# A change to a kernel

A Trainium2 kernel in Tile. Each change is traced through the code before it is run; then its result is given, and at the end why.

## The inputs

From the reference program:

~~~python
D_MODEL = 1024
BATCH = 1
SEQ = 256
DEPTH = 2
N_MIXERS = 2
N_SELF_HEADS = 12
N_MEM_HEADS = 4
HEAD_DIM = 64
SELF_WIDTH = N_SELF_HEADS * HEAD_DIM
MEM_WIDTH = N_MEM_HEADS * HEAD_DIM
MIX_WIDTH = SELF_WIDTH + MEM_WIDTH
N_MEM = 256
D_FF = -(-8 * D_MODEL // (3 * 256)) * 256
FOX_Q_BLOCK = 128
MOBA_BLOCK = 256
MOBA_TOPK = 3
MOBA_Q_CHUNK = 32
N_FOX_LAYERS = (DEPTH + 1) // 2
N_MOBA_LAYERS = DEPTH // 2
FOX_PROJ = 3 * SELF_WIDTH + N_SELF_HEADS + MEM_WIDTH
MOBA_PROJ = 3 * SELF_WIDTH + MEM_WIDTH
NEG = -1e30
RMS_EPS = 1e-6
DEPTH_2 = 1
CHUNK = 64
Q_BLOCK = 128
EPS = 1e-6
MLA_HEADS = 8
QK_NOPE = 64
QK_ROPE = 32
QK_HEAD = QK_NOPE + QK_ROPE
V_HEAD = 64
Q_LORA = 256
KV_LORA = 128
ROPE_THETA = 10000.0
LRU_WIDTH = 1024
LRU_BLOCKS = 8
LRU_BW = LRU_WIDTH // LRU_BLOCKS
CONV_WIDTH = 4
LRU_C = 8.0
PEER_HEADS = 8
N_KEYS = 128
N_EXPERTS = N_KEYS * N_KEYS
PEER_DKEY = 256
PEER_HALF = PEER_DKEY // 2
PEER_TOPK = 16
TOKEN_BLOCK = 128
_drawn_inputs = setup_inputs
def setup_inputs(seed=0):
    out = dict(first_inputs(seed))
    for name, value in second_inputs(seed + 1).items():
        if name != "x":
            out[name + "_2"] = value
    return out
def setup_inputs(seed=0):
    import zlib
    import numpy as np
    out = dict(_drawn_inputs(seed))
    spreads = {}
    factors = {'norm_mix': 3.374,
     'norm_mem': 8.0,
     'b_ada_2': 2.693,
     'norm1_g_2': 8.0,
     'q_a_norm_g_2': 8.0,
     'kv_a_norm_g_2': 8.0,
     'q_norm_g_2': 8.0,
     'k_norm_g_2': 8.0,
     'conv_b_2': 5.206,
     'b_rg_2': 30.474,
     'b_ig_2': 21.498,
     'norm2_g_2': 44.634}
    for name, (base, spread) in spreads.items():
        noise = np.random.default_rng([zlib.crc32(name.encode()), seed]).standard_normal(out[name].shape)
        drawn = base * np.exp(spread * noise) if base else spread * noise
        out[name] = __import__('jax').numpy.asarray(drawn.astype(out[name].dtype))
    for name, factor in factors.items():
        out[name] = (out[name] * factor).astype(out[name].dtype)
    return out
~~~

## The kernel

This version passes the check below. Parts that the changes do not touch are left out, as marked.

~~~python
import math
from contextlib import ExitStack
import concourse.bass as bass
import concourse.tile as tile
from concourse import mybir
from concourse._compat import with_exitstack
F32 = mybir.dt.float32
F32R = mybir.dt.float32r
I32 = mybir.dt.int32
U32 = mybir.dt.uint32
AF = mybir.ActivationFunctionType
OP = mybir.AluOpType
AX = mybir.AxisListType
D = 1024
KC = 8
T = 256
FF = 2816
NF = FF // 128
EPS = 1e-6
MASKED = 1e30
# ... lines 21 to 26 stand in the diff
        plan.append((key, ap, split))
    ada = iter(range(48))
    def add_ada(n):
        for j in [j for _, j in zip(range(n), ada)]:
            add(("ada", j), a["w_ada"][j], False)
    for i in range(2):
# ... lines 33 to 40 left out
        for b in range(2):
            add(("qm", i, b), a["w_qm"][i, b])
# ... lines 43 to 58 stand in the diff
    for n in range(8):
        add(("lx", n), a["w_lx"][n])
# ... lines 61 to 69 left out
    for n in range(8):
# ... lines 71 to 79 stand in the diff
        if key[0] == "u":
            add(key, a["expert_u"][key[1]])
        elif key[0] == "v":
# ... lines 83 to 88 stand in the diff
        if N_FIRST + g < 128:
            order.append(("u", N_FIRST + g))
        order.append(("g", g))
    order += [("u", b) for b in range(N_FIRST + 64, 128)]
# ... lines 93 to 102 left out
        if key[0] in ("lx", "lg", "mg", "query"):
# ... lines 104 to 134 left out
    def take(self, *key):
        j = self.n_taken
        assert self.plan[j][0] == key, (self.plan[j][0], key)
        for k in [k for k in self.raw if k < j and k not in self.held]:
            del self.raw[k]
        self.split_to(j + 1 + AHEAD)
        self.n_taken += 1
        return self.parts.pop(j) if self.plan[j][2] else self.raw[j]
class Net:
    def __init__(self, ctx, tc, a, out):
        self.ctx, self.tc, self.nc, self.a, self.out = ctx, tc, tc.nc, a, out
        self.const = ctx.enter_context(tc.tile_pool(name="const", bufs=1))
        self.pA = ctx.enter_context(tc.tile_pool(name="pA", bufs=4, space=bass.MemoryType.PSUM))
        self.pB = ctx.enter_context(tc.tile_pool(name="pB", bufs=4, space=bass.MemoryType.PSUM))
        self.st = Stream(tc.nc, ctx, tc, weight_plan(a))
        self.small = ctx.enter_context(tc.tile_pool(name="small", bufs=4))
    def psA(self):
        return self.pA.tile([128, 512], F32, tag="a", name="pa")
    def psB(self):
        return self.pB.tile([128, 512], F32, tag="b", name="pb")
    def mm3(self, out, s, m, start, stop):
        mm = self.nc.tensor.matmul
# ... lines 157 to 203 stand in the diff
        return p
    def transpose_chunk(self, src, kc):
        p = self.psB()
        for tt in range(2):
            self.nc.tensor.transpose(p[:, tt * 128:(tt + 1) * 128], src[:, tt, kc * 128:(kc + 1) * 128], self.ident)
        return p[:, :T]
# ... lines 210 to 212 left out
    def split(self, dst, p):
        self.nc.scalar.activation(dst[0], p, AF.Copy)
        self.nc.vector.tensor_tensor(dst[1], p, dst[0], OP.subtract)
    def xT_chunk(self, xt, kc):
        return xt[0][:, kc, :], xt[1][:, kc, :]
    def proj_t(self, p, w, xt, nk=KC, col=0, stride=128, m=128):
        for kc in range(nk):
            s = slice(kc * stride + col, kc * stride + col + m)
            self.mm3(p, (w[0][:, s], w[1][:, s]), (xt[0][:, kc, :], xt[1][:, kc, :]), kc == 0, kc == nk - 1)
    def acc_tok(self, p, w, xt, tt, kc, w0, n, start, stop):
        ts = slice(tt * 128, (tt + 1) * 128)
        self.mm3(p, (xt[0][:, kc, ts], xt[1][:, kc, ts]), (w[0][:, w0:w0 + n], w[1][:, w0:w0 + n]), start, stop)
    def scores(self, qT, kT, causal, bias, extra=None):
# ... lines 226 to 230 left out
        for tt in range(2):
# ... lines 232 to 250 left out
        for tt, (off, nk) in enumerate(R):
            nc.vector.tensor_scalar(P[:, off:off + nk], P[:, off:off + nk], inv[:, tt:tt + 1], None, op0=OP.mult)
        return P, R
    def values(self, state, v, po):
# ... lines 255 to 274 left out
        nc.tensor.matmul(po, v(0), PT[:, 0:T], start=True, stop=False, skip_group_check=True)
        if causal:
# ... lines 277 to 288 stand in the diff
            self.xt_pool = ctx.enter_context(tc.tile_pool(name="xt", bufs=1))
            self.lay = ctx.enter_context(tc.tile_pool(name="lay", bufs=1))
# ... lines 291 to 303 stand in the diff
            nc.gpsimd.affine_select(cm, cm, pattern=[[-1, T]], base=128, channel_multiplier=1,
                                    compare_op=OP.is_ge, fill=MASKED)
            self.causal = cm
            SA = lay.tile([128, 6, T], F32, name="SA")
            MB = lay.tile([128, T], F32, name="MB")
# ... lines 309 to 320 left out
            dist = lay.tile([128, T], F32, name="dist")
            nc.gpsimd.iota(dist, pattern=[[-1, T]], base=128, channel_multiplier=1,
                           allow_small_or_imprecise_dtypes=True)
# ... lines 324 to 341 stand in the diff
    def start_norm(self, g, i):
        xt = self.new_xt()
        for kc in range(KC):
            self.norm_chunk(xt, kc, g, i)
        return xt
    def norm_chunk(self, xt, kc, g, i):
        p = self.transpose_chunk(self.h, kc)
        self.split_scaled(self.xT_chunk(xt, kc), p, g[:, i * 8 + kc:i * 8 + kc + 1])
    def row_stats(self):
        ss = self.small.tile([128, 2], F32, tag="ss", name="ss")
# ... lines 352 to 359 stand in the diff
            self.nc.vector.tensor_scalar(t, p[:, :T], s, None, op0=OP.mult)
            got.append(t)
        return got
    def layer(self, i, xt):
        nc, a, st, lay = self.nc, self.a, self.st, self.lay
# ... lines 365 to 371 left out
        for kc in range(KC):
            w = st.take("v", i, kc)
            for tt in range(2):
                for nb, (w0, n) in enumerate(((0, 512), (512, 256))):
                    self.acc_tok(pv[tt][nb][:, :n], w, xt, tt, kc, w0, n, kc == 0, kc == KC - 1)
            if kc == 0:
# ... lines 378 to 386 stand in the diff
            self.split_scaled(self.xT_chunk(mt, kc), p, self.g_mem[:, i * 8 + kc:i * 8 + kc + 1])
        mkT = lay.tile([128, 2, T], F32, tag="mkT", name="mkT")
        for b in range(2):
            w = st.take("mk", i, b)
# ... lines 391 to 401 left out
        for tt in range(2):
            nc.scalar.copy(MV[:, tt, :], pm[tt][:, :T])
        heads = (lay.tile([128, KC, T], F32R, tag="hdh", name="hdh"), lay.tile([128, KC, T], F32R, tag="hdl", name="hdl"))
        qmT = lay.tile([128, 2, T], F32, tag="qmT", name="qmT")
        waiting = []
        def finish(n):
            while len(waiting) > n:
                waiting.pop(0)()
# ... lines 410 to 420 left out
        for b in range(2):
# ... lines 422 to 426 left out
            for s in range(2):
                rows = slice(s * 64, (s + 1) * 64)
                states.append(self.scores(qmT[rows, b, :], mkT[rows, b, :], False, None))
# ... lines 430 to 436 stand in the diff
            nc.vector.tensor_tensor(kT[:, c, :], p[:, :T], rb, OP.mult)
            w = st.take("q", i, c)
# ... lines 439 to 444 stand in the diff
                hd = 2 * c + s
                rows = slice(s * 64, (s + 1) * 64)
                if i == 0:
                    bias, extra = self.causal, (self.SA[rows, c, :], self.MB[rows])
                else:
                    bias = self.att.tile([128, T], F32, tag="alibi", name="alibi", bufs=2)
                    nc.gpsimd.tensor_scalar(bias, self.dist, 2.0 ** (-8.0 * (hd + 1) / 12), None, op0=OP.mult)
                    extra = None
                states.append(self.scores(qT[rows, c, :], kT[rows, c, :], True, bias, extra))
# ... lines 454 to 482 stand in the diff
                self.proj_t(p[:, T:], st.take("up", i, f), xt2)
                if f == 0:
                    rb, = self.row_bcast(r, 1.0)
                gu = self.ffn.tile([128, 2, T], F32, tag="gu", name="gu")
                nc.vector.tensor_tensor(gu, p.rearrange("p (a t) -> p a t", a=2),
                                        rb[:, None, :].to_broadcast([128, 2, T]), OP.mult)
                sg = self.ffn.tile([128, T], F32, tag="sg", name="sg")
# ... lines 490 to 514 stand in the diff
            if st.n_taken < len(st.plan) and st.plan[st.n_taken][0][0] == "ada":
                j = st.plan[st.n_taken][0][1]
                w = st.take("ada", j)
                nc.vector.tensor_tensor_reduce(out=w, in0=w, in1=self.csb, scale=1.0, scalar=0.0, op0=OP.mult,
                                               op1=OP.add, accum_out=self.mod[:, j:j + 1])
    def fox_bias(self, pf, rb):
# ... lines 521 to 527 stand in the diff
        nc.scalar.activation(e, e, AF.Ln, bias=1.0)
        nc.vector.scalar_tensor_tensor(z, z, 0.0, e, op0=OP.min, op1=OP.subtract)
        nc.vector.tensor_tensor_scan(self.MB[0:12], self.ones12, z, 0.0, op0=OP.mult, op1=OP.add)
        f2 = lay.tile([128, T], F32, name="f2")
# ... lines 532 to 538 left out
    def second_block(self):
        nc, a, tc, st = self.nc, self.a, self.tc, self.st
        with ExitStack() as ctx:
            self.b2 = ctx.enter_context(tc.tile_pool(name="b2", bufs=1))
# ... lines 543 to 550 stand in the diff
        self.experts()
    def mod_columns(self):
        nc, const = self.nc, self.const
        m = self.mod
        nc.vector.tensor_tensor(m, m, self.b_ada, OP.add)
        self.gs1 = const.tile([128, 8], F32, name="gs1")
        nc.vector.scalar_tensor_tensor(self.gs1, m[:, 8:16], 1.0, self.g1_col, op0=OP.add, op1=OP.mult)
        nc.vector.tensor_tensor(self.gs1, self.gs1, self.gf_col, OP.mult)
        self.gs2 = const.tile([128, 8], F32, name="gs2")
        nc.vector.scalar_tensor_tensor(self.gs2, m[:, 32:40], 1.0, self.g2_col, op0=OP.add, op1=OP.mult)
    def gate_rows(self, t, c0):
# ... lines 562 to 569 stand in the diff
        nc.vector.tensor_copy(posf, pos)
        ang = b2.tile([128, 2, 16], F32, name="ang")
        inv = b2.tile([128, 16], F32, name="inv")
        for k, f in enumerate(INV_FREQ):
            nc.gpsimd.memset(inv[:, k:k + 1], f)
        for tt in range(2):
            nc.vector.tensor_scalar(ang[:, tt, :], inv, posf[:, tt:tt + 1], None, op0=OP.mult)
        turns = b2.tile([128, 2, 16], F32, name="turns")
        magic = 1.5 * 2.0 ** 23
        nc.vector.tensor_scalar(turns, ang, 1.0 / (2 * math.pi), None, op0=OP.mult)
        nc.vector.tensor_scalar(turns, turns, magic, None, op0=OP.add)
        nc.vector.tensor_scalar(turns, turns, magic, None, op0=OP.subtract)
# ... lines 582 to 606 stand in the diff
        d = b2.tile([128, 8], F32, name="l_d")
        nc.vector.tensor_scalar(d, e, 2.0, None, op0=OP.add)
        nc.vector.reciprocal(d, d)
        z = b2.tile([128, 8], F32, name="l_z")
        nc.vector.tensor_tensor(z, e, d, OP.mult)
        z2 = b2.tile([128, 8], F32, name="l_z2")
        nc.vector.tensor_tensor(z2, z, z, OP.mult)
        s = b2.tile([128, 8], F32, name="l_s")
        nc.vector.memset(s, 1.0 / 17)
        for k in (15, 13, 11, 9, 7, 5, 3, 1):
            nc.vector.tensor_tensor(s, s, z2, OP.mult)
            nc.vector.tensor_scalar(s, s, 1.0 / k, None, op0=OP.add)
        nc.vector.tensor_tensor(s, s, z, OP.mult)
# ... lines 620 to 658 stand in the diff
        for b in range(4):
            w = st.take("cqkv", b)
# ... lines 661 to 665 left out
        ss = self.small.tile([128, 4], F32, tag="ssc", name="ssc")
        junk = tmp.tile([128, 256], F32, tag="junkc", name="junkc", bufs=1)
        for tt in range(2):
# ... lines 669 to 673 left out
        for tt in range(2):
# ... lines 675 to 679 left out
        self.xc = b2.tile([128, 8, T], F32, tag="xc", name="xc")
# ... lines 681 to 699 left out
        cos = self.cos[:, tt, None, :].to_broadcast([128, nh, 16])
        sin = self.sin[:, tt, None, :].to_broadcast([128, nh, 16])
# ... lines 702 to 708 left out
    def mixers(self, xt):
        nc, b2, st, tmp = self.nc, self.b2, self.st, self.tmp
# ... lines 711 to 713 left out
        for kc in range(2):
# ... lines 715 to 718 left out
        for tt in range(2):
# ... lines 720 to 723 left out
        for tt in range(2):
# ... lines 725 to 728 left out
        rr = b2.tile([128, 8, T], F32, tag="rr", name="rr")
        ii = b2.tile([128, 8, T], F32, tag="ii", name="ii")
# ... lines 731 to 735 left out
        for n in range(8):
            c = slice(n * 128, (n + 1) * 128)
            p = self.psB()
# ... lines 739 to 746 stand in the diff
            Qh = Q[:, tt, :].rearrange("p (h d) -> p h d", d=96)
            KVh = KV[:, tt, :].rearrange("p (h d) -> p h d", d=128)
            sq = tmp.tile([128, 768], F32, tag="hsq", name="hsq", bufs=1)
            ss = self.small.tile([128, 17], F32, tag="ss17", name="ss17")
# ... lines 751 to 801 left out
        po = [None]
        def finish(n):
            while len(waiting) > n:
                waiting.pop(0)()
# ... lines 806 to 814 left out
        for h in range(8):
# ... lines 816 to 821 left out
            waiting.append(head_values(h, self.scores(QT[0][:, h, :], QT[1][:, h, :], True, cm)))
# ... lines 823 to 831 left out
        yt = (b2.tile([128, 8, T], F32R, tag="xc", name="yth"), b2.tile([128, 8, T], F32R, tag="ii", name="ytl"))
        for n in range(0, 8, 2):
# ... lines 834 to 837 left out
            for k in range(2):
# ... lines 839 to 841 left out
                ya = tmp.tile([128, T], F32, tag="t1", name="ya", bufs=6)
                nc.vector.tensor_tensor(ya, mg[:, n + k, :], pa[:, k * T:(k + 1) * T], OP.mult)
                yr = tmp.tile([128, T], F32, tag="t1", name="yr", bufs=6)
                nc.vector.tensor_tensor(yr, mg[:, 8 + n + k, :], p[:, :T], OP.mult)
                nc.vector.tensor_tensor(ya, ya, yr, OP.add)
                self.split((yt[0][:, n + k, :], yt[1][:, n + k, :]), ya)
# ... lines 848 to 870 stand in the diff
            self.sumsq(self.h[:, tt, :], ss[:, tt:tt + 1], junk)
        rb, = self.row_bcast(self.rstd(ss, D, 2), 1.0)
        self.h2t = tuple(self.hx.tile([128, KC, T], F32R, tag=k, name=k) for k in ("h1h", "h1l"))
        for kc in range(KC):
            self.affine_chunk(tmp, self.h2t, kc, x2t[:, kc, :], rb, self.gs2[:, kc:kc + 1], self.mod[:, 24 + kc:25 + kc])
    def act_all(self, t, f):
        for n in range(0, t.shape[1], 4):
# ... lines 878 to 896 stand in the diff
    def cells(self, b0, b1):
# ... lines 898 to 903 left out
    def experts(self):
        nc, a, tc, st = self.nc, self.a, self.tc, self.st
# ... lines 906 to 912 stand in the diff
            self.XA = xa.tile([128, NB_A, T], F32, name="XA")
# ... lines 914 to 923 left out
            acc = None
# ... lines 925 to 951 left out
        nc, ex = self.nc, self.ex
        o = [16 * T]
        def take(n, dt=F32):
            s = scr[:, o[0]:o[0] + n]
            o[0] += n
            return s if dt == F32 else s.bitcast(dt)
# ... lines 958 to 961 left out
        for tt in range(2):
# ... lines 963 to 1022 left out
        nc, st = self.nc, self.st
# ... lines 1024 to 1031 left out
        for x, _, _ in self.cells(b - 1, b + 1):
# ... lines 1033 to 1040 left out
        nc, ex = self.nc, self.ex
# ... lines 1042 to 1059 left out
    def expert_v(self, b, acc):
        nc, ex = self.nc, self.ex
        (x, _, _), = self.cells(b, b + 1)
# ... lines 1063 to 1065 left out
        for nh in range(2):
# ... lines 1067 to 1070 left out
@with_exitstack
# ... lines 1072 to 1078 stand in the diff
    import numpy as np
    f = np.float32(1.0) / np.float32(10000.0) ** (np.arange(0, 32, 2, dtype=np.float32) / np.float32(32))
# ... lines 1081 to 1084 left out
def _layout(x):
    import numpy as np
    def arr(name):
        return np.asarray(x[name])
    def cols_t(w, n):
        k = w.shape[0] // 128
        return w.reshape(k, 128, n, 128).transpose(2, 1, 0, 3).reshape(n, 128, k * 128)
# ... lines 1092 to 1100 stand in the diff
    mem = arr("w_mem_kv")
    gu, down, wout = arr("w_gate_up"), arr("w_down"), arr("w_out")
    win = arr("w_in_2")[0]
# ... lines 1104 to 1115 stand in the diff
        "w_q": np.stack([cols_t(w[:, 0:768], 6) for w, _ in both]),
# ... lines 1117 to 1123 stand in the diff
        "w_ada": arr("w_ada_2")[0].T.reshape(48, 128, D),
        "w_cqkv": rows(win[:, 0:416], 2),
# ... lines 1126 to 1128 left out
        "w_uq": rows(arr("w_uq_2")[0], 1),
        "w_ukv": arr("w_ukv_2")[0],
        "w_rg": arr("w_rg_2")[0].transpose(1, 0, 2).reshape(128, 1024),
# ... lines 1132 to 1147 stand in the diff
    import numpy as _np
# ... lines 1149 to 1163 left out
~~~

## The check

Each version is built for the chip and then run in the instruction-level simulator with its race detector on. The run must end, and the outputs must be finite and agree with the reference within bounds. A version can fail by a data race, a semaphore race, a deadlock, NaN or inf, wrong values, a read of memory that it has not written, or a refusal by the build. The simulator fills memory that was never written with NaN and refuses most reads of bytes that still belong to an earlier tile. Tile gives a tile its slot at its first write; tiles of one tag take their slots in the order in which the code first writes them, while other ready work may be reordered; a deadlock over slots is found when the kernel is built.

## Change 1, to the kernel above

~~~diff
--- before.py
+++ after.py
@@ -21,6 +21,8 @@
 RAW_BUFS = 4
 SPLIT_BUFS = 3
 AHEAD = 2
+def down_at(f):
+    return [NF - 2, NF - 1] if f == NF else [] if f in (0, NF - 1) else [f - 1]
 def weight_plan(a):
     plan = []
     def add(key, ap, split=True):
@@ -43,16 +45,16 @@
         for c in range(6):
             add(("k", i, c), a["w_k"][i, c])
             add(("q", i, c), a["w_q"][i, c])
-        for nh in range(2):
-            for b in (3, 0, 1, 2):
-                add(("wo", i, nh, b), a["w_out"][i, nh, b])
+        for q in range(4):
+            for b in range(2):
+                add(("wo", i, q, b), a["w_out"][i, q, b])
         for f in range(NF + 1):
             if f < NF:
                 add(("gate", i, f), a["w_gate"][i, f])
                 add(("up", i, f), a["w_up"][i, f])
             add_ada(2 if f % 11 in (3, 8) else 1)
-            if f:
-                add(("down", i, f - 1), a["w_down"][i, f - 1])
+            for g in down_at(f):
+                add(("down", i, g), a["w_down"][i, g])
     add_ada(48)
     for b in range(4):
         add(("cqkv", b), a["w_cqkv"][b])
@@ -71,9 +73,9 @@
         if n % 2 == 0:
             add(("oa", n // 2), a["w_oa"][n // 2])
         add(("ol", n), a["w_ol"][n])
-    for nh in range(2):
-        for b in range(4):
-            add(("wo2", nh, b), a["w_out2"][nh, b])
+    for q in range(4):
+        for b in range(2):
+            add(("wo2", q, b), a["w_out2"][q, b])
     for n in range(16):
         add(("query", n), a["w_query"][n])
     for key in expert_order():
@@ -83,6 +85,11 @@
             add(key, a["expert_v"][key[1]])
     return plan
 N_FIRST = 64
+WARM = 14
+MIX_ORDER = (6, 7, 0, 1, 2, 3, 4, 5)
+COLS = (("g_mix", 16), ("g_mem", 16), ("g_ffn", 16), ("gf_col", 8), ("g1_col", 8), ("g2_col", 8), ("b_ada", 48),
+        ("conv_w", 32), ("conv_b", 8), ("b_rg", 8), ("b_ig", 8), ("lam", 8), ("qa_g", 2), ("kva_g", 1),
+        ("f_bias", 1))
 def expert_order():
     order = [("u", b) for b in range(N_FIRST)]
     for g in range(64):
@@ -157,47 +164,56 @@
         mm(out, s[0], m[0], start=start, stop=False)
         mm(out, s[0], m[1], start=False, stop=False)
         mm(out, s[1], m[0], start=False, stop=stop)
-    def load_cols(self, name, n):
-        t = self.const.tile([128, n], F32, name="c_" + name)
-        self.nc.gpsimd.dma_start(t, self.a[name])
-        return t
-    def load_rows(self, pool, name, n, tag=None):
+    def load_rows(self, pool, name, n):
         src = self.a[name]
-        t = pool.tile([128, n], F32, tag=tag or "r_" + name, name="r_" + name)
+        t = pool.tile([128, n], F32, name="r_" + name)
         self.nc.gpsimd.dma_start(t, bass.AP(tensor=src.tensor, offset=src.offset, ap=[[0, 128], [1, n]]))
         return t
     def setup(self):
         nc, a, const = self.nc, self.a, self.const
+        self.res = self.ctx.enter_context(self.tc.tile_pool(name="res", bufs=1))
+        self.h = self.res.tile([128, 2, D], F32, name="h")
+        for nh in range(2):
+            c = slice(nh * 512, (nh + 1) * 512)
+            (nc.sync, nc.scalar)[nh].dma_start(self.h[:, :, c], a["x"][:, :, c])
+        self.hx = self.ctx.enter_context(self.tc.tile_pool(name="hx", bufs=1))
+        n = a["cols"].shape[1]
+        cols = const.tile([128, n], F32, name="cols")
+        nc.scalar.dma_start(cols, a["cols"])
+        o = 0
+        for name, w in COLS:
+            setattr(self, name, cols[:, o:o + w])
+            o += w
+        assert o == n
         self.ident = const.tile([128, 128], F32, name="ident")
         nc.gpsimd.memset(self.ident, 1.0)
         nc.gpsimd.affine_select(self.ident, self.ident, pattern=[[1, 128]], base=0, channel_multiplier=-1,
                                 compare_op=OP.is_equal, fill=0.0)
-        self.g_mix = self.load_cols("norm_mix", 16)
-        self.g_mem = self.load_cols("norm_mem", 16)
-        self.g_ffn = self.load_cols("norm_ffn", 16)
-        self.gf_col = self.load_cols("norm_final_col", 8)
-        self.g1_col = self.load_cols("norm1", 8)
-        self.g2_col = self.load_cols("norm2", 8)
-        self.b_ada = self.load_cols("b_ada", 48)
+        self.half = const.tile([128, 16], F32, name="half")
+        nc.gpsimd.memset(self.half, -0.5)
         self.mod = const.tile([128, 48], F32, name="mod")
-        self.h = None
+        p = self.psB()
+        for _ in range(WARM):
+            nc.tensor.transpose(p[:, 0:128], self.ident, self.ident)
     def sumsq(self, src, dst, junk):
         self.nc.scalar.activation(junk, src, AF.Square, accum_out=dst)
     def rstd(self, ss, n, w):
         nc = self.nc
         ms = self.small.tile([128, w], F32, tag=f"ms{w}", name="ms")
         nc.vector.tensor_scalar(ms, ss, 1.0 / n, EPS, op0=OP.mult, op1=OP.add)
-        sq = self.small.tile([128, w], F32, tag=f"sq{w}", name="sq")
-        nc.scalar.activation(sq, ms, AF.Sqrt)
+        return self.power(ms, w)
+    def power(self, ms, w):
+        nc = self.nc
         r = self.small.tile([128, w], F32, tag=f"r{w}", name="r")
-        nc.vector.reciprocal(r, sq)
-        nc.vector.tensor_tensor(sq, r, r, OP.mult)
-        nc.vector.tensor_tensor(sq, sq, ms, OP.mult)
-        nc.vector.tensor_scalar(sq, sq, -0.5, 1.5, op0=OP.mult, op1=OP.add)
-        nc.vector.tensor_tensor(r, r, sq, OP.mult)
+        nc.gpsimd.tensor_tensor(r, ms, self.half[:, :w], OP.pow)
+        t = self.small.tile([128, w], F32, tag=f"sq{w}", name="sq")
+        nc.vector.tensor_tensor(t, r, r, OP.mult)
+        nc.vector.tensor_tensor(t, t, ms, OP.mult)
+        nc.vector.tensor_scalar(t, t, -0.5, 1.5, op0=OP.mult, op1=OP.add)
+        nc.vector.tensor_tensor(r, r, t, OP.mult)
         return r
-    def bcast_rows(self, cols, n):
-        p = self.psB()
+    def bcast_rows(self, cols, n, p=None):
+        p = p or self.psB()
         for j in range(n):
             self.nc.tensor.transpose(p[:, j * 128:(j + 1) * 128], cols[:, j:j + 1].to_broadcast([128, 128]),
                                      self.ident)
@@ -277,12 +293,6 @@
             nc.tensor.matmul(po[:, 128:T], v(1), PT[:, T:T + 128], start=False, stop=True, skip_group_check=True)
         else:
             nc.tensor.matmul(po, v(1), PT[:, T:2 * T], start=False, stop=True, skip_group_check=True)
-    def start_first(self, ctx):
-        nc, a = self.nc, self.a
-        self.res = ctx.enter_context(self.tc.tile_pool(name="res", bufs=1))
-        self.h = self.res.tile([128, 2, D], F32, name="h")
-        self.hx = ctx.enter_context(self.tc.tile_pool(name="hx", bufs=1))
-        nc.sync.dma_start(self.h, a["x"])
     def first_block(self):
         nc, a, tc = self.nc, self.a, self.tc
         with ExitStack() as ctx:
@@ -291,13 +301,8 @@
             self.att = ctx.enter_context(tc.tile_pool(name="att", bufs=4))
             self.ffn = ctx.enter_context(tc.tile_pool(name="ffn", bufs=2))
             lay = self.lay
-            memx = lay.tile([128, 2, D], F32, tag="memx", name="memx")
-            nc.scalar.dma_start(memx, a["mem"])
-            self.csb = self.load_rows(lay, "c", D)
-            self.gf = self.load_rows(lay, "norm_final", D)
-            nc.scalar.activation(self.csb, self.csb, AF.Silu)
-            self.f_bias = lay.tile([12, 1], F32, name="f_bias")
-            nc.gpsimd.dma_start(self.f_bias, a["b_fgate"])
+            rows = self.load_rows(lay, "rows", 2 * D)
+            self.csb, self.gf = rows[:, :D], rows[:, D:]
             self.junk = lay.tile([128, D], F32, name="junk")
             cm = lay.tile([128, T], F32, name="cm")
             nc.gpsimd.memset(cm, 0.0)
@@ -324,18 +329,21 @@
             nc.gpsimd.affine_select(dist, dist, pattern=[[-1, T]], base=128, channel_multiplier=1,
                                     compare_op=OP.is_ge, fill=1e33)
             self.dist = dist
-            ss = self.small.tile([128, 2], F32, tag="ss", name="ss")
-            for tt in range(2):
-                self.sumsq(memx[:, tt, :], ss[:, tt:tt + 1], self.junk)
-            r = self.rstd(ss, D, 2)
-            for tt in range(2):
-                nc.vector.tensor_scalar(memx[:, tt, :], memx[:, tt, :], r[:, tt:tt + 1], None, op0=OP.mult)
-            self.memx = memx
             xt = self.start_norm(self.g_mix, 0)
             for i in range(2):
                 xt = self.layer(i, xt)
-            self.mod_columns()
-            self.first_adaln()
+            self.first_adaln(xt)
+    def load_mem(self):
+        self.memx = self.lay.tile([128, 2, D], F32, tag="memx", name="memx")
+        self.nc.scalar.dma_start(self.memx, self.a["mem"])
+    def norm_mem(self):
+        nc, memx = self.nc, self.memx
+        ss = self.small.tile([128, 2], F32, tag="ss", name="ss")
+        for tt in range(2):
+            self.sumsq(memx[:, tt, :], ss[:, tt:tt + 1], self.junk)
+        r = self.rstd(ss, D, 2)
+        for tt in range(2):
+            nc.vector.tensor_scalar(memx[:, tt, :], memx[:, tt, :], r[:, tt:tt + 1], None, op0=OP.mult)
     def new_xt(self):
         return (self.xt_pool.tile([128, KC, T], F32R, tag="xth", name="xth"),
                 self.xt_pool.tile([128, KC, T], F32R, tag="xtl", name="xtl"))
@@ -352,8 +360,8 @@
         for tt in range(2):
             self.sumsq(self.h[:, tt, :], ss[:, tt:tt + 1], self.junk)
         return self.rstd(ss, D, 2)
-    def row_bcast(self, r, *scales):
-        p = self.bcast_rows(r, 2)
+    def row_bcast(self, r, *scales, p=None):
+        p = self.bcast_rows(r, 2, p)
         got = []
         for k, s in enumerate(scales):
             t = self.lay.tile([128, T], F32, tag=f"rb{k}", name="rb")
@@ -378,9 +386,13 @@
                 rb, rbq = self.row_bcast(r, 1.0, -0.125)
                 if i == 0:
                     self.fox_bias(pf, rb)
+                    self.load_mem()
         for tt in range(2):
             for nb, (w0, n) in enumerate(((0, 512), (512, 256))):
                 nc.scalar.activation(V[:, tt, w0:w0 + n], pv[tt][nb][:, :n], AF.Copy, scale=r[:, tt:tt + 1])
+        if i == 0:
+            self.norm_mem()
+            self.csilu()
         mt = (lay.tile([128, KC, T], F32R, tag="hdh", name="mth"), lay.tile([128, KC, T], F32R, tag="hdl", name="mtl"))
         for kc in range(KC):
             p = self.transpose_chunk(self.memx, kc)
@@ -430,7 +442,7 @@
             pair_values(states, lambda s, kb, b=b: MV[:, kb, (2 * b + s) * 64:(2 * b + s + 1) * 64], 6 + b)
         kT = lay.tile([128, 6, T], F32, tag="kT", name="kT")
         qT = lay.tile([128, 6, T], F32, tag="qT", name="qT")
-        for c in range(6):
+        def keys_queries(c):
             w = st.take("k", i, c)
             p = self.psB()
             self.proj_t(p[:, :T], w, xt)
@@ -439,6 +451,10 @@
             p = self.psB()
             self.proj_t(p[:, :T], w, xt)
             nc.vector.tensor_tensor(qT[:, c, :], p[:, :T], rbq, OP.mult)
+        keys_queries(0)
+        for c in range(6):
+            if c < 5:
+                keys_queries(c + 1)
             finish(2)
             states = []
             for s in range(2):
@@ -454,29 +470,17 @@
             pair_values(states, lambda s, kb, c=c: V[:, kb, (2 * c + s) * 64:(2 * c + s + 1) * 64], c)
             finish(2)
         xt2 = self.new_xt()
-        for nh in range(2):
-            po = [self.psA(), self.psA()]
-            for k, b in enumerate((3, 0, 1, 2)):
-                w = st.take("wo", i, nh, b)
-                if nh == 0 and k == 1:
-                    finish(0)
-                for j in range(2):
-                    for tt in range(2):
-                        self.acc_tok(po[tt], w, heads, tt, 2 * b + j, j * 512, 512, k == 0 and j == 0,
-                                     k == 3 and j == 1)
-                if nh == 1 and k == 1:
-                    for kc in range(4):
-                        self.norm_chunk(xt2, kc, self.g_ffn, i)
-            for tt in range(2):
-                hs = self.h[:, tt, nh * 512:(nh + 1) * 512]
-                nc.vector.tensor_tensor(hs, hs, po[tt], OP.add)
-        for kc in range(4, 8):
-            self.norm_chunk(xt2, kc, self.g_ffn, i)
+        def residual(q, p):
+            hs = self.h[:, :, q * 256:(q + 1) * 256]
+            nc.vector.tensor_tensor(hs, hs, p.rearrange("p (t c) -> p t c", t=2), OP.add)
+        self.out_proj(("wo", i), heads, MIX_ORDER, residual,
+                      lambda kc: self.norm_chunk(xt2, kc, self.g_ffn, i), lambda: finish(0))
+        if i == 0:
+            self.prepare_second()
         r = self.row_stats()
         acc = [[self.psA(), self.psA()] for _ in range(2)]
-        pend = None
+        prods = {}
         for f in range(NF + 1):
-            nxt = None
             if f < NF:
                 p = self.psB()
                 self.proj_t(p[:, :T], st.take("gate", i, f), xt2)
@@ -490,25 +494,43 @@
                 nc.scalar.activation(sg, gu[:, 0, :], AF.Silu)
                 pr = self.ffn.tile([128, T], F32, tag="pr", name="pr")
                 nc.vector.tensor_tensor(pr, sg, gu[:, 1, :], OP.mult)
-                nxt = (self.ffn.tile([128, 1, T], F32R, tag="prh", name="prh"),
-                       self.ffn.tile([128, 1, T], F32R, tag="prl", name="prl"))
-                self.split((nxt[0][:, 0, :], nxt[1][:, 0, :]), pr)
+                prods[f] = (self.ffn.tile([128, 1, T], F32R, tag="prh", name="prh"),
+                            self.ffn.tile([128, 1, T], F32R, tag="prl", name="prl"))
+                self.split((prods[f][0][:, 0, :], prods[f][1][:, 0, :]), pr)
             self.ada(2 if f % 11 in (3, 8) else 1)
-            if f:
-                w = st.take("down", i, f - 1)
-                for nh in range(2):
+            blocks = [(g, st.take("down", i, g)) for g in down_at(f)]
+            for nh in range(2):
+                for g, w in blocks:
                     for tt in range(2):
-                        self.acc_tok(acc[tt][nh], w, pend, tt, 0, nh * 512, 512, f == 1, f == NF)
-            pend = nxt
-        xt = self.new_xt() if i == 0 else None
+                        self.acc_tok(acc[tt][nh], w, prods[g], tt, 0, nh * 512, 512, g == 0, g == NF - 1)
+        if i:
+            return acc
+        xt = self.new_xt()
         for nh in range(2):
             for tt in range(2):
                 hs = self.h[:, tt, nh * 512:(nh + 1) * 512]
                 nc.vector.tensor_tensor(hs, hs, acc[tt][nh], OP.add)
-            if i == 0:
-                for kc in range(4 * nh, 4 * nh + 4):
-                    self.norm_chunk(xt, kc, self.g_mix, 1)
+            for kc in range(4 * nh, 4 * nh + 4):
+                self.norm_chunk(xt, kc, self.g_mix, 1)
         return xt
+    def csilu(self):
+        self.nc.scalar.activation(self.csb, self.csb, AF.Silu)
+    def out_proj(self, key, x, order, evict, after, between=None):
+        for q in range(4):
+            p = self.psA()
+            w = [self.st.take(*key, q, b) for b in range(2)]
+            for tt in range(2):
+                for j in range(8):
+                    if q == 0 and tt == 0 and j == 6 and between is not None:
+                        between()
+                    self.acc_tok(p[:, tt * 256:(tt + 1) * 256], w[j // 4], x, tt, order[j], j % 4 * 256, 256, j == 0,
+                                 j == 7)
+            evict(q, p)
+            if q:
+                after(2 * q - 2)
+                after(2 * q - 1)
+        after(6)
+        after(7)
     def ada(self, n):
         nc, st = self.nc, self.st
         for _ in range(n):
@@ -521,7 +543,7 @@
         nc, lay = self.nc, self.lay
         z = lay.tile([12, T], F32, name="fz")
         nc.vector.tensor_tensor(z, pf[0:12, :T], rb[0:12], OP.mult)
-        nc.vector.tensor_scalar(z, z, self.f_bias, None, op0=OP.add)
+        nc.vector.tensor_scalar(z, z, self.f_bias[0:12], None, op0=OP.add)
         e = lay.tile([12, T], F32, name="fe")
         nc.scalar.activation(e, z, AF.Abs)
         nc.scalar.activation(e, e, AF.Exp, scale=-1.0)
@@ -543,8 +565,8 @@
             self.att = ctx.enter_context(tc.tile_pool(name="att2", bufs=3))
             self.tmp = ctx.enter_context(tc.tile_pool(name="tmp2", bufs=2))
             self.lay = self.b2
-            self.angles()
-            self.lru_consts()
+            rows = self.load_rows(self.b2, "rows_qk", 192)
+            self.q_g, self.k_g = rows[:, 0:96], rows[:, 96:192]
             xt = self.h2t
             self.latents(xt)
             self.mixers(xt)
@@ -562,8 +584,11 @@
         for k in range(2):
             p = self.bcast_rows(self.mod[:, c0 + 4 * k:c0 + 4 * k + 4], 4)
             self.nc.vector.tensor_copy(t[:, k * 512:(k + 1) * 512], p)
+    def prepare_second(self):
+        self.angles()
+        self.lru_consts()
     def angles(self):
-        nc, b2 = self.nc, self.b2
+        nc, b2, const = self.nc, self.lay, self.const
         pos = b2.tile([128, 2], I32, name="pos")
         nc.gpsimd.dma_start(pos, self.a["positions"])
         posf = b2.tile([128, 2], F32, name="posf")
@@ -582,25 +607,16 @@
         for c in TWO_PI:
             nc.vector.scalar_tensor_tensor(ang, turns, -c, ang, op0=OP.mult, op1=OP.add)
         nc.vector.tensor_scalar(ang, ang, PI_BELOW, -PI_BELOW, op0=OP.min, op1=OP.max)
-        self.sin = b2.tile([128, 2, 16], F32, name="sin")
+        self.sin = const.tile([128, 2, 16], F32, name="sin")
         nc.scalar.activation(self.sin, ang, AF.Sin)
         half = b2.tile([128, 2, 16], F32, name="half")
         nc.scalar.activation(half, ang, AF.Sin, scale=0.5)
         nc.vector.tensor_tensor(half, half, half, OP.mult)
-        self.cos = b2.tile([128, 2, 16], F32, name="cos")
+        self.cos = const.tile([128, 2, 16], F32, name="cos")
         nc.vector.tensor_scalar(self.cos, half, -2.0, 1.0, op0=OP.mult, op1=OP.add)
     def lru_consts(self):
-        nc, b2 = self.nc, self.b2
-        def cols(name, n):
-            t = b2.tile([128, n], F32, name="l_" + name)
-            nc.gpsimd.dma_start(t, self.a[name])
-            return t
-        self.conv_w, self.conv_b = cols("conv_w", 32), cols("conv_b", 8)
-        self.b_rg, self.b_ig = cols("b_rg", 8), cols("b_ig", 8)
-        self.qa_g, self.kva_g = cols("q_a_norm", 2), cols("kv_a_norm", 1)
-        self.q_g = self.load_rows(b2, "q_norm", 96)
-        self.k_g = self.load_rows(b2, "k_norm", 96)
-        lam = cols("lru_lambda", 8)
+        nc, b2, const = self.nc, self.lay, self.const
+        lam = self.lam
         e = b2.tile([128, 8], F32, name="l_e")
         nc.scalar.activation(e, lam, AF.Abs)
         nc.scalar.activation(e, e, AF.Exp, scale=-1.0)
@@ -620,39 +636,57 @@
         neg = b2.tile([128, 8], F32, name="l_neg")
         nc.vector.tensor_scalar(neg, lam, -1.0, 0.0, op0=OP.mult, op1=OP.max)
         nc.vector.scalar_tensor_tensor(s, s, 2.0, neg, op0=OP.mult, op1=OP.add)
-        self.decay = b2.tile([128, 8], F32, name="decay")
-        nc.vector.tensor_scalar(self.decay, s, -8.0, None, op0=OP.mult)
+        self.decay = const.tile([128, 16], F32, name="decay")
+        for k, c in enumerate((-8.0, 8.0)):
+            nc.vector.tensor_scalar(self.decay[:, 8 * k:8 * k + 8], s, c, None, op0=OP.mult)
     def affine_chunk(self, pool, xt, kc, src, rb, g, sh):
         nc = self.nc
         t = pool.tile([128, T], F32, tag="t1", name="aff", bufs=6)
         nc.vector.tensor_tensor(t, src, rb, OP.mult)
         nc.vector.tensor_scalar(t, t, g, sh, op0=OP.mult, op1=OP.add)
         self.split(self.xT_chunk(xt, kc), t)
-    def first_adaln(self):
-        nc, lay, gf, junk = self.nc, self.lay, self.gf, self.junk
-        ht = lay.tile([128, KC, T], F32, tag="memx", name="ht")
-        for kc in range(KC):
-            p = self.transpose_chunk(self.h, kc)
-            nc.scalar.copy(ht[:, kc, :], p)
-        ss = self.small.tile([128, 4], F32, tag="ss4", name="ss4")
-        for tt in range(2):
-            self.sumsq(self.h[:, tt, :], ss[:, tt:tt + 1], junk)
-            nc.vector.tensor_tensor(self.h[:, tt, :], self.h[:, tt, :], gf, OP.mult)
-            self.sumsq(self.h[:, tt, :], ss[:, 2 + tt:3 + tt], junk)
-        rf = self.rstd(ss[:, 0:2], D, 2)
-        s2 = self.small.tile([128, 2], F32, tag="s2", name="s2")
-        nc.vector.tensor_tensor(s2, ss[:, 2:4], rf, OP.mult)
-        nc.vector.tensor_tensor(s2, s2, rf, OP.mult)
-        r1 = self.rstd(s2, D, 2)
-        both = self.small.tile([128, 2], F32, tag="both", name="both")
-        nc.vector.tensor_tensor(both, rf, r1, OP.mult)
-        rb, = self.row_bcast(both, 1.0)
+    def first_adaln(self, acc):
+        nc, gf, junk = self.nc, self.gf, self.junk
+        self.mod_columns()
+        ss = self.small.tile([128, 8], F32, tag="ss8", name="ss8")
+        ps = []
+        for nh in range(2):
+            c = slice(nh * 512, (nh + 1) * 512)
+            for tt in range(2):
+                hs = self.h[:, tt, c]
+                nc.vector.tensor_tensor(hs, hs, acc[tt][nh], OP.add)
+            for k in range(2):
+                p = self.psB()
+                for j in range(2):
+                    kc = 4 * nh + 2 * k + j
+                    for tt in range(2):
+                        nc.tensor.transpose(p[:, j * T + tt * 128:j * T + (tt + 1) * 128],
+                                            self.h[:, tt, kc * 128:(kc + 1) * 128], self.ident)
+                ps.append(p)
+            for tt in range(2):
+                hs = self.h[:, tt, c]
+                hg = self.ffn.tile([128, 512], F32, tag="gu", name="hg")
+                eng = nc.vector if tt == 0 else nc.gpsimd
+                eng.tensor_tensor(hg, hs, gf[:, c], OP.mult)
+                self.sumsq(hg, ss[:, 2 * tt + nh:2 * tt + nh + 1], junk[:, :512])
+                self.sumsq(hs, ss[:, 4 + 2 * tt + nh:5 + 2 * tt + nh], junk[:, 512:])
+        s4 = self.small.tile([128, 4], F32, tag="s4", name="s4")
+        s8 = ss.rearrange("p (k n) -> p k n", n=2)
+        nc.vector.tensor_tensor(s4, s8[:, :, 0], s8[:, :, 1], OP.add)
+        nc.vector.tensor_scalar(s4, s4, 1.0 / D, None, op0=OP.mult)
+        mf = self.small.tile([128, 2], F32, tag="mf", name="mf")
+        nc.vector.tensor_scalar(mf, s4[:, 2:4], EPS, None, op0=OP.add)
+        mb = self.small.tile([128, 2], F32, tag="mb", name="mb")
+        nc.vector.scalar_tensor_tensor(mb, mf, EPS, s4[:, 0:2], op0=OP.mult, op1=OP.add)
+        rb, = self.row_bcast(self.power(mb, 2), 1.0, p=self.psA())
         xt = self.h2t = tuple(self.hx.tile([128, KC, T], F32R, tag=k, name=k) for k in ("h1h", "h1l"))
         for kc in range(KC):
-            self.affine_chunk(self.ffn, xt, kc, ht[:, kc, :], rb, self.gs1[:, kc:kc + 1], self.mod[:, kc:kc + 1])
-        for tt in range(2):
-            nc.vector.tensor_scalar(self.h[:, tt, :], self.h[:, tt, :], rf[:, tt:tt + 1], None, op0=OP.mult)
-        return xt
+            self.affine_chunk(self.ffn, xt, kc, ps[kc // 2][:, kc % 2 * T:(kc % 2 + 1) * T], rb,
+                              self.gs1[:, kc:kc + 1], self.mod[:, kc:kc + 1])
+        rf = self.power(mf, 2)
+        for tt in range(2):
+            nc.vector.scalar_tensor_tensor(self.h[:, tt, :], self.h[:, tt, :], rf[:, tt:tt + 1], gf,
+                                           op0=OP.mult, op1=OP.mult)
     def latents(self, xt):
         nc, b2, st, tmp = self.nc, self.b2, self.st, self.tmp
         pc = [self.psA(), self.psA()]
@@ -739,8 +773,10 @@
             nc.tensor.matmul(p[:, :T], w_rg[:, c], self.xc[:, n, :], start=True, stop=True)
             nc.tensor.matmul(p[:, T:], w_ig[:, c], self.xc[:, n, :], start=True, stop=True,
                              skip_group_check=True)
-            nc.scalar.activation(rr[:, n, :], p[:, :T], AF.Sigmoid, bias=self.b_rg[:, n:n + 1])
-            nc.scalar.activation(ii[:, n, :], p[:, T:], AF.Sigmoid, bias=self.b_ig[:, n:n + 1])
+            nc.scalar.activation(rr[:, n, :], p[:, :T], AF.Identity, bias=self.b_rg[:, n:n + 1])
+            nc.scalar.activation(ii[:, n, :], p[:, T:], AF.Identity, bias=self.b_ig[:, n:n + 1])
+        self.act_all(rr, AF.Sigmoid)
+        self.act_all(ii, AF.Sigmoid)
         QT = [b2.tile([96, 8, T], F32, tag=f"QT{k}", name=f"QT{k}") for k in range(2)]
         scale = 96.0 ** -0.5
         def heads_norm(tt):
@@ -848,23 +884,14 @@
         gate = b2.tile([128, D], F32, tag="f1", name="gate1")
         self.gate_rows(gate, 16)
         x2t = b2.tile([128, KC, T], F32, tag="gl", name="x2t")
-        for nh in range(2):
-            acc = [self.psA(), self.psA()]
-            for b in range(4):
-                w = st.take("wo2", nh, b)
-                for j in range(2):
-                    for tt in range(2):
-                        self.acc_tok(acc[tt], w, yt, tt, 2 * b + j, j * 512, 512, b == 0 and j == 0, b == 3 and j == 1)
-                if nh == 1 and b == 1:
-                    for kc in range(4):
-                        nc.scalar.copy(x2t[:, kc, :], self.transpose_chunk(self.h, kc))
-            for tt in range(2):
-                c = slice(nh * 512, (nh + 1) * 512)
-                t = tmp.tile([128, 512], F32, tag="hsq", name="x2", bufs=1)
-                nc.vector.tensor_tensor(t, gate[:, c], acc[tt], OP.mult)
-                nc.vector.tensor_tensor(self.h[:, tt, c], self.h[:, tt, c], t, OP.add)
-        for kc in range(4, 8):
-            nc.scalar.copy(x2t[:, kc, :], self.transpose_chunk(self.h, kc))
+        def residual(q, p):
+            c = slice(q * 256, (q + 1) * 256)
+            t = tmp.tile([128, 2, 256], F32, tag="hsq", name="x2", bufs=1)
+            nc.vector.tensor_tensor(t, gate[:, None, c].to_broadcast([128, 2, 256]),
+                                    p.rearrange("p (t c) -> p t c", t=2), OP.mult)
+            nc.vector.tensor_tensor(self.h[:, :, c], self.h[:, :, c], t, OP.add)
+        self.out_proj(("wo2",), yt, range(8), residual,
+                      lambda kc: nc.scalar.copy(x2t[:, kc, :], self.transpose_chunk(self.h, kc)))
         junk = b2.tile([128, D], F32, tag="f2", name="junk3")
         ss = self.small.tile([128, 2], F32, tag="ss", name="ss")
         for tt in range(2):
@@ -878,19 +905,17 @@
             self.nc.scalar.activation(t[:, n:n + 4, :], t[:, n:n + 4, :], f)
     def recurrence_terms(self, n, rr, ii):
         nc, tmp = self.nc, self.tmp
-        la = tmp.tile([128, T], F32, tag="t1", name="la", bufs=6)
-        nc.vector.tensor_scalar(la, rr[:, n, :], self.decay[:, n:n + 1], None, op0=OP.mult)
-        nc.scalar.activation(rr[:, n, :], la, AF.Exp)
-        u = tmp.tile([128, T], F32, tag="t1", name="lu", bufs=6)
-        nc.scalar.activation(u, la, AF.Tanh, scale=-1.0)
-        nc.vector.tensor_scalar(la, u, 1.0, None, op0=OP.add)
-        nc.vector.reciprocal(la, la)
-        nc.gpsimd.tensor_tensor(ii[:, n, :], ii[:, n, :], self.xc[:, n, :], OP.mult)
-        nc.vector.tensor_tensor(self.xc[:, n, :], u, la, OP.mult)
+        xc = self.xc[:, n, :]
+        nc.gpsimd.tensor_tensor(ii[:, n, :], ii[:, n, :], xc, OP.mult)
+        nc.scalar.activation(xc, rr[:, n, :], AF.Tanh, scale=self.decay[:, 8 + n:9 + n])
+        nc.scalar.activation(rr[:, n, :], rr[:, n, :], AF.Exp, scale=self.decay[:, n:n + 1])
+        a2 = tmp.tile([128, T], F32, tag="t1", name="a2", bufs=6)
+        nc.gpsimd.tensor_tensor(a2, rr[:, n, :], rr[:, n, :], OP.mult)
+        nc.vector.scalar_tensor_tensor(xc, a2, 1.0, xc, op0=OP.add, op1=OP.mult)
     def recurrence(self, rr, ii):
         nc = self.nc
         for n in (0, 4):
-            nc.scalar.activation(self.xc[:, n:n + 4, :], self.xc[:, n:n + 4, :], AF.Sqrt, scale=2.0)
+            nc.scalar.activation(self.xc[:, n:n + 4, :], self.xc[:, n:n + 4, :], AF.Sqrt)
         for n in range(8):
             nc.gpsimd.tensor_tensor(ii[:, n, :], ii[:, n, :], self.xc[:, n, :], OP.mult)
             nc.vector.tensor_tensor_scan(rr[:, n, :], rr[:, n, :], ii[:, n, :], 0.0, op0=OP.mult, op1=OP.add)
@@ -906,7 +931,7 @@
         with ExitStack() as ctx:
             xa = ctx.enter_context(tc.tile_pool(name="xa", bufs=1))
             xb = ctx.enter_context(tc.tile_pool(name="xb", bufs=1))
-            self.ex = ex = ctx.enter_context(tc.tile_pool(name="ex", bufs=8))
+            self.ex = ex = ctx.enter_context(tc.tile_pool(name="ex", bufs=7))
             slots = xa.tile([128, 3, T], F32, name="slots")
             iota = xa.tile([128, 128], F32, name="iota")
             nc.gpsimd.iota(iota, pattern=[[1, 128]], base=0, channel_multiplier=0, allow_small_or_imprecise_dtypes=True)
@@ -1072,7 +1097,6 @@
 def two_blocks_kernel(ctx: ExitStack, tc: tile.TileContext, a, out):
     net = Net(ctx, tc, a, out)
     net.setup()
-    net.start_first(ctx)
     net.first_block()
     net.second_block()
 def _inv_freq():
@@ -1092,9 +1116,10 @@
     def rows(w, per):
         k, n = w.shape
         return w.reshape(k // 128 // per, per, 128, n).transpose(0, 2, 1, 3).reshape(-1, 128, per * n)
-    def halves(w):
-        return w.reshape(4, 2, 128, 2, 512).transpose(3, 0, 2, 1, 4).reshape(2, 4, 128, 1024)
-    def col(v, n):
+    def quarters(w, order):
+        w = w.reshape(8, 128, 4, 256)[list(order)].reshape(2, 4, 128, 4, 256)
+        return w.transpose(3, 0, 2, 1, 4).reshape(4, 2, 128, 1024)
+    def col(v):
         return v.reshape(-1, 128).T
     fox, moba = arr("w_in_fox")[0], arr("w_in_moba")[0]
     both = [(fox, 2316), (moba, 2304)]
@@ -1104,12 +1129,13 @@
     out = {
         "x": arr("x").reshape(2, 128, D).transpose(1, 0, 2),
         "mem": arr("mem").reshape(2, 128, D).transpose(1, 0, 2),
-        "norm_mix": col(arr("norm_mix"), 8), "norm_mem": col(arr("norm_mem"), 8),
-        "norm_ffn": col(arr("norm_ffn"), 8), "norm_final": arr("norm_final"),
-        "norm_final_col": col(arr("norm_final"), 8),
-        "norm1": col(arr("norm1_g_2"), 8), "norm2": col(arr("norm2_g_2"), 8),
-        "b_ada": col(arr("b_ada_2"), 48), "b_fgate": arr("b_fgate").reshape(12, 1),
-        "c": arr("c_2").reshape(D),
+        "cols": np.concatenate(
+            [col(arr(k)) for k in ("norm_mix", "norm_mem", "norm_ffn", "norm_final", "norm1_g_2", "norm2_g_2",
+                                   "b_ada_2", "conv_w_2", "conv_b_2", "b_rg_2", "b_ig_2", "lru_lambda_2",
+                                   "q_a_norm_g_2", "kv_a_norm_g_2")]
+            + [np.pad(arr("b_fgate").reshape(12, 1), ((0, 116), (0, 0)))], axis=1),
+        "rows": np.concatenate([arr("c_2").reshape(D), arr("norm_final")]),
+        "rows_qk": np.concatenate([arr("q_norm_g_2").reshape(96), arr("k_norm_g_2").reshape(96)]),
         "w_f": fox[:, 2304:2316].reshape(8, 128, 12).transpose(1, 0, 2).reshape(128, 96),
         "w_v": np.stack([rows(w[:, 1536:2304], 1) for w, _ in both]),
         "w_k": np.stack([cols_t(w[:, 768:1536], 6) for w, _ in both]),
@@ -1117,7 +1143,7 @@
         "w_qm": np.stack([cols_t(w[:, o:o + 256], 2) for w, o in both]),
         "w_mk": np.stack([cols_t(w[:, 0:256], 2) for w in mem]),
         "w_mv": np.stack([rows(w[:, 256:512], 4) for w in mem]),
-        "w_out": np.stack([halves(w) for w in wout]),
+        "w_out": np.stack([quarters(w, MIX_ORDER) for w in wout]),
         "w_gate": np.stack([cols_t(w[:, :FF], NF) for w in gu]),
         "w_up": np.stack([cols_t(w[:, FF:], NF) for w in gu]),
         "w_down": down.reshape(2, NF, 128, D),
@@ -1132,16 +1158,12 @@
         "w_ig": arr("w_ig_2")[0].transpose(1, 0, 2).reshape(128, 1024),
         "w_oa": arr("w_o_attn_2")[0].reshape(4, 128, 4, 256).transpose(2, 1, 0, 3).reshape(4, 128, 1024),
         "w_ol": cols_t(arr("w_o_lru_2")[0], 8),
-        "w_out2": halves(arr("w_out_2")[0]),
+        "w_out2": quarters(arr("w_out_2")[0], range(8)),
         "w_query": cols_t(arr("w_query_2")[0], 16),
         "sub_keys": arr("sub_keys_2")[0].reshape(16, 128, 128).transpose(2, 0, 1).reshape(128, 2048),
         "expert_u": arr("expert_u_2")[0].reshape(128, 128, 8, 128).transpose(1, 3, 2, 0).reshape(128, 128, 1024),
         "expert_v": arr("expert_v_2")[0].reshape(128, 128, D).transpose(1, 0, 2),
         "positions": arr("positions_2").reshape(2, 128).T,
-        "q_a_norm": col(arr("q_a_norm_g_2"), 2), "kv_a_norm": col(arr("kv_a_norm_g_2"), 1),
-        "q_norm": arr("q_norm_g_2").reshape(96), "k_norm": arr("k_norm_g_2").reshape(96),
-        "conv_w": col(arr("conv_w_2"), 32), "conv_b": col(arr("conv_b_2"), 8),
-        "b_rg": col(arr("b_rg_2"), 8), "b_ig": col(arr("b_ig_2"), 8), "lru_lambda": col(arr("lru_lambda_2"), 8),
     }
     return {k: np.ascontiguousarray(v) for k, v in out.items()}
 def kernel(**inputs):
~~~

### Trace

1. The hunks, in order.
- `down_at(f)`: down blocks 20 and 21 both move to trip f = 22.
- Plan: `wo` and `wo2` become 4 quarters × 2 blocks.
- `WARM`, `MIX_ORDER`, `COLS`: constants.
- `setup`: `h` loaded in two halves, one `cols` tile, `self.half`, 14 warm transposes into a `b` tile; `rstd` uses GpSimd `pow`.
- `first_block`: `rows`; `memx` load, norm and `csilu` move into layer 0.
- `keys_queries` runs one head pair ahead.
- `out_proj`: one `a` bank per quarter.
- FFN: `prods` (tags `prh`, `prl`, bufs 2); layer 1 returns `acc`.
- `prepare_second`: angles and LRU constants move into `lay` and `const`; `decay` becomes [128, 16].
- `first_adaln`: four `b` tiles held, `row_bcast` on `a`.
- Sigmoids batched; `recurrence_terms` rewritten; `ex` bufs 8 to 7.
- Layout: `quarters`, `cols`, `rows`, `rows_qk`.

2. Down blocks. `down_at(0)` = [], `down_at(1)` = [0], `down_at(20)` = [19], `down_at(21)` = [], `down_at(22)` = [20, 21]. Each g appears once, and plan and `take` call the same function after the same ada count. `start` is `g == 0`, `stop` is `g == 21`; at f = 22 each `acc[tt][nh]` gets 20 before 21.
Do the product slots suffice? `prods[21]` takes the slot of `prods[19]`, last read at f = 20. At f = 22 no new product is made, so 20 and 21 fill the two slots.
Two split weights are held at f = 22. Taking j+1 calls `split_to(j + 4)`. If that bound is exclusive, splits j to j+3 are traced against `SPLIT_BUFS = 3`. The split of j+3 then waits for the readers of j, which need only j and j+1. Those two already hold slots, so the matmuls can proceed. The same shape occurs in `out_proj` with `w = [take b=0, take b=1]`. The body of `split_to` is left out.

3. `out_proj` layout. `quarters` gives element [q, b, p, j4·256 + c] = w[chunk order[4b + j4], row p, column q·256 + c]. The kernel reads `w[j // 4]` at `j % 4 * 256` against `x` chunk `order[j]`, which is the same chunk. The second block uses `range(8)` on both sides.

4. Two groups in one bank. tt = 0 writes columns 0:256 for j = 0..7, then tt = 1 starts with `start=True` at 256:512. The Trainium skill, "PSUM — Partial Sum Buffer", says a first matmul clears the written bits of the whole bank but not the data, and warns about two groups open at once. Here tt = 0 has stopped at j = 7 before tt = 1 starts, and matmuls start and complete in program order, so the groups never overlap. `evict` reads both halves afterwards through `p (t c) -> p t c`, matching `h[:, :, q*256:(q+1)*256]`.

5. Are `heads` chunks written before `out_proj` reads them? At q = 0, tt = 0 the reads before `between()` are chunks 6, 7, 0, 1, 2, 3; chunks 4 and 5 come at j = 6, 7, after `finish(0)`. The old order (3, 0, 1, 2) read only chunks 6, 7 before `finish(0)`, so chunks 0 to 3 are new early reads. The loop ends each trip with `finish(2)`, so at most two entries wait. With one entry per pair, the waiting ones are pairs 4 and 5; with one per head, pair 5 only. Either way chunk 3 is written already. `pair_values` is left out, including which PSUM tag it takes while `p` is open; the old code ran `finish(0)` with two `a` tiles open, the new one with one.

6. `after` calls. After quarter q ≥ 1, chunks 2q−2 and 2q−1 cover columns (q−1)·256 to q·256, updated by the previous `evict`. q = 1, 2, 3 give 0..5; `after(6)`, `after(7)` follow the last evict. All eight chunks of `xt2` and `x2t` are written.

7. PSUM slots in `first_adaln`. `ps` holds four `b` tiles until the affine chunks. Would `row_bcast` ask for a fifth? It is given `p=self.psA()`; `p or self.psB()` keeps it provided the tile is truthy. The four `acc` tiles have had their last reads in the adds, so an `a` slot frees. `mod_columns`, `power` and `affine_chunk` take no PSUM in the printed lines. The reads `tensor_tensor(t, src, rb)` have one PSUM input only. The final scaling of `h` is traced after the transposes and squares that read it.

8. The maths there. `ss` column 2tt+nh holds Σ(h·gf)², column 4+2tt+nh holds Σh²; pairing with n = 2 gives `s4` = [hg0, hg1, h0, h1]/D. The old factor was rf·(mean(hg²)·rf² + eps)^−½ with rf² = 1/mf, which equals (mean(hg²) + eps·mf)^−½ = `mb`^−½. `gs1` still carries `gf_col`. `hg` at [128, 512] fp32 is 2 KiB, equal to tag `gu`; its GpSimd form touches SBUF only.

9. `power`. `ms` > 0 and `half[:, :w]` is memset in `setup` to width 16. Is any w above 16? The tile `ss17` has 17 columns, and the lines that call `rstd` on it (751 to 801) are left out, so the width passed is not visible. On `OP.pow` for GpSimd `tensor_tensor` the Trainium skill does not say. Both points stay open.

10. Recurrence. Old: u = tanh(−la), 2u/(1+u) = 1 − a². New: tanh(+8s·r)·(1 + a²) = (1 − a²)/(1 + a²)·(1 + a²) = 1 − a², so `Sqrt` without `scale=2.0` is right. With s ≥ 0 and r ≥ 0 the root's argument is not negative. GpSimd reads `xc` before Tanh overwrites it, and Tanh reads `rr` before the in-place Exp, both in trace order for Tile to enforce. `act_all` covers 0:4 and 4:8 of `rr` and `ii`.

11. Moved reads. `COLS` widths 16, 16, 16, 8, 8, 8, 48, 32, 8, 8, 8, 8, 2, 1, 1 follow the concatenation order; `f_bias[0:12]` is the padded column. `csilu` runs in layer 0 before the first printed `self.ada`, in the FFN loop. `load_mem` at kc = 0 precedes `norm_mem`, which precedes the `memx` transposes. `sin`, `cos` and `decay` live in `const`, so they outlive `lay`. The name `half` in `lay` is in a different pool from `self.half`. The warm transposes read `ident` after its `affine_select`, and their tile has no reader.

12. `keys_queries(c + 1)` keeps the plan order k0, q0, k1, q1, and writes slices c+1 before their use. `ex` at 7 bufs could deadlock if eight tiles of one tag are live; those lines are left out. Space growth is small, and the `ex` cut offsets the `const` growth.

13. No printed line yields a certain fault. The open points, in the order met, are a build refusal of GpSimd `pow`, a width of 17 against `half`, and a slot deadlock from `ex` or the split stream. The riskiest new access that is visible is the early read of `heads` chunk 3, closed by the last `finish(2)` and `between()` at `j == 6`. The forecast is a pass.

Verdict before the run: it passes the check (chance of passing: 62 in 100).

### Result

The version passed the check.

## Why change 1 passed

A near version read memory that it had not written, or went out of bounds:

~~~text
RuntimeError: Attempt to read data for sbuf tensor hdh_611 (id: 88) accessed memory that's potentially conflicting with
  - mth_439 (line 396, id: 72)
~~~

From that version to this one:

~~~diff
--- before.py
+++ after.py
@@ -522,8 +522,8 @@
             for tt in range(2):
                 for j in range(8):
+                    if q == 0 and tt == 0 and j == 6 and between is not None:
+                        between()
                     self.acc_tok(p[:, tt * 256:(tt + 1) * 256], w[j // 4], x, tt, order[j], j % 4 * 256, 256, j == 0,
                                  j == 7)
-                if q == 0 and tt == 0 and between is not None:
-                    between()
             evict(q, p)
             if q:
~~~

The most exposed place is `out_proj` reading `heads` while writers of `heads` still sit in `waiting`. `heads` takes tags `hdh` and `hdl`, the same tags as `mt` (`name="mth"`), and `lay` has `bufs=1`. A chunk of `heads` not yet written therefore still holds `mt`'s bytes.

`MIX_ORDER = (6, 7, 0, 1, 2, 3, 4, 5)` puts chunks 4 and 5 at j = 6 and j = 7. The head loop ends with `finish(2)`, which leaves at most two entries. The line `if q == 0 and tt == 0 and j == 6 and between is not None: between()` traces `finish(0)` before those two reads.

The near version calls `between()` after the whole j loop of tt = 0, so `acc_tok` reads chunk 5 before the pending writers are traced. The message names that pair: a read of `hdh_611` on bytes of `mth_439`. It gives no chunk; likely chunk 5.

The rule comes from the code and the message: a deferred write must be traced before its first reader, since dependencies follow trace order. In the kernel before the change, `if nh == 0 and k == 1: finish(0)` protected these reads, after only chunks 6 and 7. The version was not run on the chip.

The trace in hindsight. The forecast was right. Step 5 decided it: chunks 6, 7, 0, 1, 2, 3 are read before `between()`, and chunks 4 and 5 after `finish(0)`. Step 1 is wrong that down blocks 20 and 21 both move to trip 22: block 21 was taken at f = 22 before the change too, so only block 20 moves. Step 13 is wrong that `between()` helps to close the read of chunk 3: that read is at j = 5, before `between()`, so `finish(2)` alone closes it, and the read that depends on `between()` is that of chunk 5. Its open points are also not in the order met, since the split stream comes up in step 2 and the width before `pow` in step 9. The other steps are not found false. The trace did not note that `heads` shares its slots with `mt`, which is what the near version's message shows.

Step 2 rested on the left-out `split_to`, step 5 on `pair_values`, step 7 on a guess that the tile is truthy, step 9 on the `ss17` lines, step 12 on the `ex` lines. The result settles for the build and simulator: GpSimd `OP.pow` is accepted, `half` is wide enough, and neither `ex` at 7 nor two held split weights deadlocks. `OP.pow` on the chip: not run.

To carry over. When a change reorders the consumer of a tile whose writes are deferred through a queue such as `waiting`, list the chunks read before the flush call and check that each one's writer is already traced. Check also which earlier tile shares the tag, since its bytes are what an early read meets.
